# A change to a kernel

A Trainium2 kernel in raw Bass. Each change is traced through the code before it is run; then its result is given, and at the end why.

## The inputs

From the reference program:

~~~python
D_MODEL = 1024
BATCH = 1
SEQ = 512
DEPTH = 2
N_MEM = 256
NORM_EPS = 1e-6
A_HEAD_DIM = 64
A_WIDTH = D_MODEL // 2
A_HEADS = A_WIDTH // A_HEAD_DIM
A_DECAY_LORA = 64
A_ICLR_LORA = 64
A_GATE_LORA = 128
A_COLS = 3 * A_WIDTH + A_DECAY_LORA + A_ICLR_LORA + A_GATE_LORA
A_GN_EPS = 64e-5
B_HEAD_DIM = 64
B_WIDTH = D_MODEL // 2
B_HEADS = B_WIDTH // B_HEAD_DIM
B_COLS = 4 * B_WIDTH
RET_CHUNK = 128
ROPE_BASE = 10000.0
HYB_COLS = A_COLS + B_COLS
C_HEAD_DIM = 64
C_V_DIM = 2 * C_HEAD_DIM
C_HEADS = D_MODEL // C_V_DIM
Q_BLOCK = 128
REL_BUCKETS = 32
REL_MAX_DIST = 128
X_HEADS = 4
X_HEAD_DIM = D_MODEL // X_HEADS
D_FF = 4 * D_MODEL
N_EVEN = (DEPTH + 1) // 2
N_ODD = DEPTH // 2
MEM_LEN = 256
EPS = 1e-6
NEG_INF = -1e30
FORCE_SCORE = 1e4
POOL_WIDTH = D_MODEL // 2
POOL_WINDOWS = (2, 4, 8, 16)
POOL_GROUPS = len(POOL_WINDOWS)
POOL_GROUP_DIM = POOL_WIDTH // POOL_GROUPS
DN_WIDTH = D_MODEL - POOL_WIDTH
DN_HEAD_DIM = 128
DN_HEADS = DN_WIDTH // DN_HEAD_DIM
def setup_inputs(seed=0):
    out = dict(first_inputs(seed))
    for name, value in second_inputs(seed + 1).items():
        if name != "x":
            out[name + "_2"] = value
    return out
def setup_inputs(seed=0):
    import zlib
    import numpy as np
    out = dict(_drawn_inputs(seed))
    spreads = {}
    factors = {'mem_norm_w': 8.0,
     'norm_cross_w': 8.0,
     'rwkv_w2': 5.689,
     'rwkv_ln_w': 6.351,
     'rwkv_ln_b': 4.937,
     'ret_ln_w': 5.169,
     'diff_lq1': 5.17,
     'diff_lq2': 8.0,
     'diff_ln_w': 6.114,
     'a_o_norm_2': 3.269,
     'c_ln_2': 3.265,
     'c_pe_k_2': 8.0,
     'c_pe_v_2': 2.906,
     'xa_ln_2': 8.0,
     'xa_mem_ln_2': 6.455}
    for name, (base, spread) in spreads.items():
        noise = np.random.default_rng([zlib.crc32(name.encode()), seed]).standard_normal(out[name].shape)
        drawn = base * np.exp(spread * noise) if base else spread * noise
        out[name] = jnp.asarray(drawn.astype(out[name].dtype))
    for name, factor in factors.items():
        out[name] = (out[name] * factor).astype(out[name].dtype)
    return out
~~~

## The kernel

This version passes the check below. Parts that the changes do not touch are left out, as marked.

~~~python
from contextlib import ExitStack, contextmanager
from functools import partial
import math
import numpy as np
import concourse.bass as bass
from concourse import mybir
F32 = mybir.dt.float32
F32R = mybir.dt.float32r
ACT = mybir.ActivationFunctionType
ALU = mybir.AluOpType
AX = mybir.AxisListType
P = 128
# ... lines 13 to 18 left out
FF = 4 * D
# ... lines 20 to 25 left out
SPLIT = 2
# ... lines 27 to 37 left out
def mlp_blocks(w1, w2, layer):
    G = FF // 512
# ... lines 40 to 84 left out
    out, at = {}, 0
# ... lines 86 to 89 left out
def constants():
# ... lines 91 to 93 left out
    row, col = (i % CH)[:, None], np.arange(CH)[None, :]
# ... lines 95 to 144 left out
        self.sem, self.total, self.base = sem, 0, 0
# ... lines 146 to 148 left out
    def at(self, n):
        return self.base + n
# ... lines 151 to 157 left out
        sb = lambda name, shape, dt=F32: ctx.enter_context(nc.sbuf_tensor(name, shape, dt))
        self.ps = ctx.enter_context(nc.psum_tensor("ps", [P, 8, 512], F32))
        self.hT = sb("hT", [P, KD, T])
        self.raw = [sb(f"w_raw{s}", [P, BW]) for s in range(RAW)]
        self.whi = [sb(f"w_hi{s}", [P, BW], F32R) for s in range(SPLIT)]
        self.wlo = [sb(f"w_lo{s}", [P, BW], F32R) for s in range(SPLIT)]
# ... lines 164 to 170 left out
        self.before = self.tri[:, 0, :]
# ... lines 172 to 177 left out
        self.tile_done = self.counter("linear_tile_done")
# ... lines 179 to 186 left out
        at = self.vec_at[name][0] + col
# ... lines 188 to 191 left out
            def sb(name, shape, dt=F32):
                self.uses[name] = self.uses.get(name, 0) + 1
                name = name if self.uses[name] == 1 else f"{name}_{self.uses[name]}"
                return ctx.enter_context(self.nc.sbuf_tensor(name, shape, dt, side=side))
# ... lines 196 to 253 left out
def linear(c, name, x_hi, x_lo, n_tok, forms, act_evac=None, dve_evac=None, norm=None, side=None, tables=None, beside=None, start=None):
# ... lines 255 to 279 left out
    with c.stage("linear_tile_taken", "linear_tile_scaled") as (block, taken, scaled):
# ... lines 281 to 302 left out
        def _(pe):
            for i, ((b, _, _), (form, w, t0, n)) in enumerate(zip(blocks, shapes)):
                pe.wait_ge(c.lo_made.sem, b + 1)
                whi = c.whi[b % SPLIT][:, 0:KD * w].rearrange("p (k w) -> p k w", k=KD)
                wlo = c.wlo[b % SPLIT][:, 0:KD * w].rearrange("p (k w) -> p k w", k=KD)
# ... lines 308 to 384 left out
        self.c, self.sums, self.dim, self.eps = c, sums, dim, eps
        self.var, self.std, self.r, self.half, self.rstd = (col[:, i, :] for i in range(5))
        self.summed, self.var_ready, self.root_ready, self.step, self.ready = \
# ... lines 388 to 392 left out
        c, r, half, step = self.c, self.r, self.half, self.step
# ... lines 394 to 401 left out
    def __init__(self, c, name, sums, dim, eps, col, turn=0):
        self.c, self.sums, self.dim, self.eps, self.turn = c, sums, dim, eps, turn
        self.var, self.std, self.r, self.half, self.rstd = col
        open_signal = c.counter if turn else c.begin
        self.var_ready, self.root_ready, self.step = (open_signal(f"{name}_{part}") for part in ("var_ready", "root_ready", "root_step"))
# ... lines 407 to 418 left out
class Parts:
    def __init__(self, c, src, weight, hi, lo, name="x"):
        self.c, self.src, self.weight, self.hi, self.lo = c, src, weight, hi, lo
        self.hi_ready, self.lo_ready = c.begin(f"{name}_hi_ready"), c.begin(f"{name}_lo_ready")
# ... lines 423 to 426 left out
        hi = self.hi[:, k, :].bitcast(F32)
# ... lines 428 to 435 left out
    def wait_lo(self, pe, k):
        pe.wait_ge(self.lo_ready.sem, self.lo_ready.at(k + 1))
# ... lines 438 to 441 left out
        sb = self.scope.__enter__()
# ... lines 443 to 454 left out
        hi, lo, self.both = self.room
# ... lines 456 to 466 left out
class Squares:
    def __init__(self, c):
        self.c, self.scope = c, c.memory("right")
        self.room = self.scope.__enter__()("a_square", [P, 3, T])
        self.total = self.room[:, 0, :]
        self.made, self.added = c.begin("square_ready"), c.begin("square_added")
# ... lines 473 to 476 left out
    def square(self, act, k):
        if k >= 3:
            act.wait_ge(self.added.sem, self.added.at(k - 2))
        act.activation(self.place(k), self.c.hT[:, k, :], ACT.Square).then_inc(self.made.sem, self.made.up())
    def add(self, dve, k):
        dve.wait_ge(self.made.sem, self.made.at(k + 1))
        self.c.link(dve, dve.tensor_tensor(self.total, self.total, self.place(k), ALU.add), self.added)
class Added:
# ... lines 485 to 499 left out
    def act(self, act, i):
        added = self.tiles_taken
        for t in (2 * i, 2 * i + 1):
            if t < Ahead.EARLY:
                act.wait_ge(added.sem, added.at(t + 1))
                self.ahead.hi_part(act, t)
                self.ahead.squares.square(act, t)
class Norm:
    POOL, plan = 3, None
    def __init__(self, c, src, n_tok, weight, out_hi, out_lo, buf, col, source=None, row=None, ahead=None):
        self.late, self.row, self.ahead = row is not None, row, ahead
        self.c, self.src, self.weight, self.hi, self.lo, self.buf, self.source = c, src, weight, out_hi, out_lo, buf, source
# ... lines 512 to 515 left out
        self.landed, self.square, self.added, self.spread, self.normed, self.hi_ready, self.lo_pool, self.lo_dve = \
# ... lines 517 to 534 left out
    def sums(self, pe, added=KD - 1):
        pe.wait_ge(self.added.sem, self.added.at(added))
# ... lines 537 to 544 left out
    def lo_part(self, eng, k, done):
        eng.wait_ge(self.hi_ready.sem, self.hi_ready.at(k + 1))
        eng.tensor_tensor(self.lo[:, k, :], self.buf[:, k, 0:self.n_tok], self.hi[:, k, :].bitcast(F32), ALU.subtract).then_inc(done.sem, done.up())
# ... lines 548 to 568 left out
    def late_row(self, act):
        act.wait_ge(self.spread.sem, self.spread.at(1))
        act.activation(self.row, self.c.ps[:, 5, 0:self.n_tok], ACT.Copy).then_inc(self.row_ready.sem, self.row_ready.up())
# ... lines 572 to 638 left out
class SquaredNorm(Norm):
    def __init__(self, c, ahead, col, row):
        super().__init__(c, c.hT, T, None, ahead.hi, ahead.lo, ahead.squares.room, col, row=row, ahead=ahead)
        self.tiles_taken = c.counter("linear_tile_taken")
    def square_last(self, act):
        act.wait_ge(self.added.sem, self.added.at(0))
        act.activation(self.buf[:, 1, :], self.src[:, KD - 1, :], ACT.Square).then_inc(self.square.sem, self.square.up())
    def add_last(self, dve):
        dve.wait_ge(self.square.sem, self.square.at(1))
        dve.tensor_tensor(self.buf[:, 0, :], self.buf[:, 0, :], self.buf[:, 1, :], ALU.add).then_inc(self.added.sem, self.added.up())
# ... lines 649 to 653 left out
class FinalNorm:
# ... lines 655 to 658 left out
        self.squared, self.added, self.summed, self.spread, self.applied, self.stored = \
# ... lines 660 to 664 left out
    def square(self, act, k):
        act.wait_ge(self.residual.sem, self.sum_taken(k))
        if k >= 3:
            act.wait_ge(self.added.sem, self.added.at(k - 2))
        act.activation(self.place(k), self.c.hT[:, k, :], ACT.Square).then_inc(self.squared.sem, self.squared.up())
    def add(self, dve, k):
        total = self.place(0)
        dve.wait_ge(self.squared.sem, self.squared.at(k + 1))
        self.c.link(dve, dve.tensor_tensor(total, total, self.place(k), ALU.add), self.added)
    def finish_pe(self, pe, banks_free):
        c = self.c
        banks_free(pe)
        pe.wait_ge(self.added.sem, self.added.at(KD - 1))
        for p in range(NT):
            mm = pe.matmul(c.ps[:, 0, p:p + 1], self.place(0)[:, P * p:P * p + P], c.ones[:, 0:1], start=True, stop=True)
        mm.then_inc(self.summed.sem, self.summed.up())
        pe.wait_ge(self.roots.step.sem, self.roots.step.at(4))
        for p in range(NT):
            mm = pe.matmul(c.ps[:, 1, P * p:P * p + P], self.roots.rstd[:, p:p + 1].broadcast_to([P, P]), c.ident, start=True, stop=True)
        mm.then_inc(self.spread.sem, self.spread.up())
# ... lines 685 to 700 left out
class DoubleNorm(Norm):
    def __init__(self, c, n_tok, first_weight, ahead, buf, buf2, col, row, row1):
        super().__init__(c, c.hT, n_tok, None, ahead.hi, ahead.lo, buf, col, row=row, ahead=ahead)
# ... lines 704 to 706 left out
        self.cols = [[col[:, 5 * m + i, 0:n] for i in range(5)] for m in range(2)]
# ... lines 708 to 718 left out
    def late_row(self, act):
        act.wait_ge(self.spread.sem, self.spread.at(1))
        act.activation(self.row, self.c.ps[:, 5, 0:self.n_tok], ACT.Copy).then_inc(self.row_ready.sem, self.row_ready.up())
# ... lines 722 to 736 left out
    def late_products(self, pe, t):
        n = self.n_tok // P
        if t == 2:
            pe.wait_ge(self.added.sem, self.added.at(2 * (KD - 1)))
# ... lines 741 to 762 left out
        self.c, self.src, self.hi, self.lo = c, src, hi, lo
# ... lines 764 to 773 left out
HT = T // 2
FIRST, SECOND = slice(0, HT), slice(HT, T)
class MixedTokens:
    def __init__(self, c, x_hi, x_lo, sb, scratch):
        self.c, self.x = c, scratch
        self.t_hi, self.t_lo = ([sb(f"mlp_t_{part}{i}", [P, 4, HT], F32R)[:, :, :] for i in range(3)] for part in ("hi", "lo"))
        self.scaled, self.made, self.hi_ready, self.lo_ready = (c.begin(n) for n in ("scaled", "tokens_mixed", "mixed_hi_ready", "mixed_lo_ready"))
        low, high = slice(0, 4), slice(4, 8)
        self.t1, self.t3, self.t2, self.t4 = (scratch[:, k, q] for k, q in ((low, FIRST), (low, SECOND), (high, SECOND), (high, FIRST)))
        self.kept = [self.t1, self.t3, self.t2, self.t4]
# ... lines 784 to 795 left out
    def mix_others(self, dve):
# ... lines 797 to 802 left out
        self.mix(dve, self.t4, self.t4, self.t2)
    def hi_part(self, act, n):
        act.wait_ge(self.made.sem, self.made.at(n + 1))
        act.activation(self.parts[n][0], self.kept[n], ACT.Copy).then_inc(self.hi_ready.sem, self.hi_ready.up())
    def lo_part(self, dve, n):
        dve.wait_ge(self.hi_ready.sem, self.hi_ready.at(n + 1))
        dve.tensor_tensor(self.parts[n][1], self.kept[n], self.parts[n][0].bitcast(F32), ALU.subtract).then_inc(self.lo_ready.sem, self.lo_ready.up())
def mlp(c, name, following=None, final=None):
    G = FF // 512
    blocks = c.where[name]
    b0, off0, _ = blocks[0]
    tile0 = c.tile_done.total
    ends = [2, 4]
    for g in range(G - 1):
# ... lines 817 to 823 stand in the diff
        norm = SquaredNorm(c, c.ahead, sb("norm_col", [P, 5, NT]), sb("norm_row", [P, T])[:, :])
        room = sb("mlp_u", [P, 8, T])
# ... lines 826 to 833 stand in the diff
                (block, relu_ready, u_ready, u_hi_ready, u_lo_ready, sum_taken, step_hi, step_lo, weights_mixed, copied, added):
            norm.emit(block)
            mixed = MixedTokens(c, x_hi, x_lo, sb, room)
# ... lines 837 to 845 stand in the diff
            raw_quarter = lambda n, i: c.raw[(b0 + n) % RAW][:, BW // 2 * i:BW // 2 * i + BW // 2].rearrange("p (k w) -> p k w", w=HT)
# ... lines 847 to 853 stand in the diff
                    for g in (1, 2):
                        group(g, lambda f: (f(g + 2) - f(g)) * turn + f(g))
                for signal, n in counts:
                    signal.up(n, G - 1)
            @block.sync
            def _(sp):
                with sp.Fori(0, G - 1) as g:
                    for j in range(4):
# ... lines 862 to 864 left out
                c.loaded += 4 * (G - 1)
                c.load_ahead(sp, blocks[-1][0] + 1 + RAW)
            def weights_landed(eng, at, n):
                b = b0 + n(1)
                eng.wait_ge(c.landed[b % RAW].sem, at(lambda g: 16 * ((b0 + n(g)) // RAW + 1)))
            @block.scalar
            def _(act):
                def hi_part(at, n):
                    b = b0 + n(1)
                    weights_landed(act, at, n)
                    act.wait_ge(c.tile_done.sem, at(lambda g: c.tiles_end[b0 + n(g) - SPLIT]))
                    act.activation(c.whi[b % SPLIT][:, :], c.raw[b % RAW][:, :], ACT.Copy).then_inc(c.hi_made.sem, 1)
# ... lines 877 to 884 stand in the diff
                        act.wait_ge(c.tile_done.sem, at(lambda g: tile0 + ends[4 * g + s // 2]))
                    else:
                        act.wait_ge(c.tile_done.sem, at(lambda g: tile0 + ends[4 * g + 1] + (1, 3, 4)[s - 4]))
                    act.activation(slot_half(c.whi, s), source, ACT.Copy).then_inc(step_hi.sem if s < SMALL else c.hi_made.sem, 1)
                def u_part(h, at, shift, p):
                    act.wait_ge(relu_ready.sem, at(lambda g: relu_ready.at(4 * (g + shift) + p + 1)))
                    x, hi = (pieces[p][0], u_place(u_hi, p, h)) if shift else (u[:, p, :], u_hi[0][:, p, :])
# ... lines 892 to 897 stand in the diff
                    if g == 0:
                        u_part(0, at, 0, 0)
                        u_part(0, at, 0, 1)
                    step_part(at, 2)
                    step_part(at, 3)
                    if g == 0:
# ... lines 904 to 919 stand in the diff
                    u_part(g + 1, at, 1, 2)
                    u_part(g + 1, at, 1, 3)
                norm.square_last(act)
                c.make_hi(act, b0 + 1, BW)
                mixed.scale(act, range(4), norm.parts.weight)
                norm.roots.root(act)
                mixed.scale(act, range(4, 8), norm.parts.weight)
                mixed.hi_part(act, 0)
# ... lines 928 to 934 stand in the diff
                c.make_hi(act, b0 + 4 * G - 1, BW)
                for n in range(2):
                    if n == 1 and b0 + 4 * G < len(c.blocks):
                        c.make_hi(act, b0 + 4 * G, c.blocks[b0 + 4 * G][2])
                    if ahead:
                        if n == 0:
                            ahead.wait_combined(act)
                        for k in ((0, 1, 2), (3, 4, 5, 6))[n]:
                            act.wait_ge(sum_taken.sem, sum_taken.at(8 * (G - 1) + k + 1))
                            ahead.hi_part(act, k)
                if ending:
                    for k in range(KD):
                        ending.square(act, k)
                    ending.finish_act(act)
            @block.vector
            def _(dve):
                def lo_part(at, n):
                    b = b0 + n(1)
                    dve.wait_ge(c.hi_made.sem, at(lambda g: b0 + n(g) + 1))
                    dve.tensor_tensor(c.wlo[b % SPLIT][:, :], c.raw[b % RAW][:, :],
                                      c.whi[b % SPLIT][:, :].bitcast(F32), ALU.subtract).then_inc(c.lo_made.sem, 1)
                def mix(at, n, out, a, b, op):
                    if n:
                        dve.wait_ge(weights_mixed.sem, at(lambda g: weights_mixed.at(4 * g + n)))
                    if n >= 2:
                        dve.wait_ge(step_lo.sem, at(lambda g: step_lo.at(SMALL * g + (1, 2)[n - 2])))
                    dve.tensor_tensor(out, a, b, op).then_inc(weights_mixed.sem, 1)
                def step_part(at, s):
                    *_, sources = factors(2)
                    if s < SMALL:
                        dve.wait_ge(step_hi.sem, at(lambda g: step_hi.at(SMALL * g + s + 1)))
                    else:
                        dve.wait_ge(c.hi_made.sem, at(lambda g: b0 + 4 * g + s - 2))
                    dve.tensor_tensor(slot_half(c.wlo, s), sources[s][0], slot_half(c.whi, s).bitcast(F32), ALU.subtract) \
                       .then_inc(step_lo.sem if s < SMALL else c.lo_made.sem, 1)
# ... lines 970 to 984 stand in the diff
                    dve.tensor_tensor(lo, x, hi.bitcast(F32), ALU.subtract).then_inc(u_lo_ready.sem, 1)
                def sum_part(at, t, ends_at):
                    dve.wait_ge(c.tile_done.sem, at(lambda g: tile0 + ends_at(g) + t + 1))
                    dve.tensor_tensor(c.hT[:, t, :], c.hT[:, t, :], c.ps[:, 4 + t % 4, :], ALU.add).then_inc(sum_taken.sem, 1)
                def group(g, at):
                    a11, a12, a21, a22, _ = factors(2)
                    weights_landed(dve, at, lambda g: 4 * g + 2)
                    weights_landed(dve, at, lambda g: 4 * g + 3)
                    if g:
                        dve.wait_ge(weights_mixed.sem, at(lambda g: weights_mixed.at(4 * g)))
                    mix(at, 0, s1, a21, a22, ALU.add)
                    mix(at, 1, a21, a11, a21, ALU.subtract)
                    step_part(at, 0)
                    step_part(at, 1)
                    if g == 0:
                        relu_tile(2)
                        relu_tile(3)
                    mix(at, 2, a11, s1, a11, ALU.subtract)
                    if g:
# ... lines 1004 to 1037 stand in the diff
                    u_part(g + 1, at, 1, 2)
                    u_part(g + 1, at, 1, 3)
                    for t in range(4):
                        sum_part(at, t, lambda g: ends[4 * g + 3])
                norm.add_last(dve)
                c.make_lo(dve, b0 + 1, BW)
                mixed.mix_first(dve)
                norm.roots.refine(dve)
                mixed.mix_others(dve)
                for n in range(3):
                    mixed.lo_part(dve, n)
                dve.wait_ge(norm.row_ready.sem, norm.row_ready.at(1))
# ... lines 1050 to 1056 stand in the diff
                for t in range(4, 8):
                    sum_part(lambda f: f(G - 1), t, lambda g: ends[4 * g - 1])
                c.make_lo(dve, b0 + 4 * G - 1, BW)
                if ahead:
                    ahead.combine(dve)
                for t in range(8):
                    if t == 4 and b0 + 4 * G < len(c.blocks):
                        c.make_lo(dve, b0 + 4 * G, c.blocks[b0 + 4 * G][2])
                    if ahead and t:
                        ahead.lo_part(dve, t - 1)
                    sum_part(lambda f: f(0), t, lambda g: ends[4 * G - 3])
                    if ending and t >= 2:
                        ending.add(dve, t - 1)
# ... lines 1070 to 1073 left out
            def _(pe):
# ... lines 1075 to 1078 left out
                def hidden_first():
                    at = lambda f: f(0)
                    for j in range(2):
                        whi, wlo = weights(at, lambda g: j, KD)
                        for i in range(2):
# ... lines 1084 to 1086 left out
                            for k in range(KD):
                                if t == 0:
                                    norm.parts.wait_hi(pe, k)
                                pe.matmul(c.ps[:, t, :], whi[:, k, cols], x_hi[:, k, :], start=k == 0, stop=False)
                                pe.matmul(c.ps[:, t, :], wlo[:, k, cols], x_hi[:, k, :], start=False, stop=False)
                                if t == 0:
                                    norm.parts.wait_lo(pe, k)
                                mm = pe.matmul(c.ps[:, t, :], whi[:, k, cols], x_lo[:, k, :], start=False, stop=k == KD - 1)
                            mm.then_inc(c.tile_done.sem, 1)
                            norm.late_products(pe, t)
                def hidden(g, at):
                    for s, (_, _, x) in enumerate(steps):
                        if s < SMALL:
# ... lines 1100 to 1124 stand in the diff
                        whi, wlo = weights(at, lambda g: n(g) + j, 4)
                        if j == 0:
                            pe.wait_ge(u_lo_ready.sem, at(lambda g: u_lo_ready.at(4 * g + 4)))
                        for i in range(4):
                            if j:
                                pe.wait_ge(sum_taken.sem, at(lambda g: sum_taken.at(8 * g + i + 1)))
                            elif before:
                                pe.wait_ge(sum_taken.sem, at(lambda g: sum_taken.at(8 * g - 4 + i + 1)))
                            cols = slice(P * i, P * i + P)
                            for k in range(4):
                                pe.matmul(c.ps[:, 4 + i, :], whi[:, k, cols], u_hi[g % 2][:, k, :], start=k == 0, stop=False)
                                pe.matmul(c.ps[:, 4 + i, :], whi[:, k, cols], u_lo[g % 2][:, k, :], start=False, stop=False)
                                mm = pe.matmul(c.ps[:, 4 + i, :], wlo[:, k, cols], u_hi[g % 2][:, k, :], start=False, stop=k == 3)
                            mm.then_inc(c.tile_done.sem, 1)
                def group(g, at):
                    hidden(g, at)
                    back(g, at, lambda g: 4 * g + 4, g > 0)
                hidden_first()
                groups(pe, group, [])
# ... lines 1144 to 1150 stand in the diff
                    ending.finish_sp(sp)
    c.close_chain()
    c.ahead.squares.close()
    if following:
        c.ahead = ahead
    else:
        c.ahead.close()
def tile_evac(dst, scale=1.0):
# ... lines 1159 to 1161 left out
class QuarterNorm(Norm):
# ... lines 1163 to 1178 left out
        self.square, self.added = self.tile_squared, self.tile_added
    def start(self):
        super().start()
        self.square, self.added = self.tile_squared, self.tile_added
# ... lines 1183 to 1215 left out
    def lo_quarters(self, which, dve):
        for n in which:
            src, hi, lo = self.places[n]
            dve.wait_ge(self.parts_hi.sem, self.parts_hi.at(n + 1))
            dve.tensor_tensor(lo, src, hi.bitcast(F32), ALU.subtract).then_inc(self.parts_lo.sem, self.parts_lo.up())
# ... lines 1221 to 1240 left out
def linear_by_quarters(c, name, quarters, out, tiles_taken, kv_tiles):
# ... lines 1242 to 1247 left out
    steps = [(0, 0, "b11"), (0, 1, "b21"), (1, 0, "t2"), (1, 1, "t3"), (0, 0, "t4"), (1, 0, "t1"), (1, 1, "b22")]
    operands = quarters.operands
    s1 = [quarters.x22, quarters.x11]
    first_product, sums = quarters.x12[:, 0:2, :], [quarters.x12[:, 2:4, :], quarters.x21[:, 0:2, :], quarters.x21[:, 2:4, :]]
    with c.stage("step_hi_made", "step_lo_made", "weights_mixed", "copied", "products_added") as (block, step_hi, step_lo, weights_mixed, copied, added):
        quarter = lambda b, i: c.raw[b % RAW][:, BW // 2 * i:BW // 2 * i + BW // 2].rearrange("p (k w) -> p k w", w=HT)
        half = lambda w, n, s: w[(tops[n] + steps[s][0]) % SPLIT][:, BW // 2 * steps[s][1]:BW // 2 * steps[s][1] + BW // 2].rearrange("p (k w) -> p k w", w=HT)
        product = lambda n, s: c.ps[:, 4 * (n % 2) + s % 4, :].rearrange("p (i q) -> p i q", q=HT)
# ... lines 1256 to 1258 left out
        def factors(n):
            a11, a12, a21, a22 = quarter(tops[n], 0), quarter(tops[n], 1), quarter(tops[n] + 1, 0), quarter(tops[n] + 1, 1)
# ... lines 1261 to 1271 left out
        def _(act):
            def step_part(n, s):
                source, mixes = factors(n)[-1][s]
                if mixes:
                    act.wait_ge(weights_mixed.sem, weights_mixed.at(4 * n + mixes))
                else:
                    landed(act, tops[n] + 1)
                if s in (2, 3):
                    act.wait_ge(c.tile_done.sem, base + 7 * n - (3 - s) if n else c.tiles_end[tops[0] - 1])
                else:
                    act.wait_ge(c.tile_done.sem, base + 7 * n + (1, 3, 4)[s - 4])
                done = step_hi if s < 6 else c.hi_made
                act.activation(half(c.whi, n, s), source, ACT.Copy).then_inc(done.sem, done.up() if s < 6 else 1)
            quarters.hi_quarters((6,), act)
            for n in range(units):
                step_part(n, 2)
                step_part(n, 3)
                if n:
                    act.wait_ge(added.sem, added.at(7 * n))
                else:
                    act.wait_ge(quarters.parts_lo.sem, quarters.parts_lo.at(5))
                act.wait_ge(c.tile_done.sem, base + 7 * n + 1)
                act.activation(first_product, product(n, 0), ACT.Copy).then_inc(copied.sem, copied.up())
# ... lines 1295 to 1300 left out
        def _(dve):
            def mix(n, i, out, a, b, op):
                if i:
                    dve.wait_ge(weights_mixed.sem, weights_mixed.at(4 * n + i))
                if i >= 2:
                    dve.wait_ge(c.lo_made.sem, tops[n] + 1)
                dve.tensor_tensor(out, a, b, op).then_inc(weights_mixed.sem, weights_mixed.up())
            def step_part(n, s):
                if s < 6:
                    dve.wait_ge(step_hi.sem, step_hi.at(4 * n + s - 1))
                else:
                    dve.wait_ge(c.hi_made.sem, tops[n] + 2)
                done = step_lo if s < 6 else c.lo_made
                dve.tensor_tensor(half(c.wlo, n, s), factors(n)[-1][s][0], half(c.whi, n, s).bitcast(F32), ALU.subtract) \
                   .then_inc(done.sem, done.up() if s < 6 else 1)
            def add(n, out, a, s, known=0):
                dve.wait_ge(c.tile_done.sem, base + 7 * n + s + 1)
                if known:
                    dve.wait_ge(added.sem, added.at(7 * n + known))
                dve.tensor_tensor(out, a, product(n, s), ALU.add).then_inc(added.sem, added.up())
            def first_mixes(n):
                a11, _, a21, a22, _ = factors(n)
# ... lines 1323 to 1329 left out
            for n in range(units):
                a11, a12, _, _, _ = factors(n)
# ... lines 1332 to 1337 left out
                dve.wait_ge(copied.sem, copied.at(n + 1))
                add(n, corner(n, 0), first_product, 1)
                if n:
                    dve.wait_ge(added.sem, added.at(7 * n))
# ... lines 1342 to 1360 left out
        def _(pe):
            for n in range(units):
                for s, (_, _, x) in enumerate(steps):
                    if s in (0, 1, 6):
                        pe.wait_ge(c.lo_made.sem, tops[n] + (2 if s == 6 else 1))
                    else:
                        pe.wait_ge(step_lo.sem, step_lo.at(4 * n + s - 1))
                    if s == 4:
                        pe.wait_ge(copied.sem, copied.at(n + 1))
                    elif s > 4:
                        pe.wait_ge(added.sem, added.at(7 * n + s - 4))
                    if n == 0 and s < 4:
                        pe.wait_ge(tiles_taken.sem, tiles_taken.at(kv_tiles - 3 + s))
                    if n == 0:
                        pe.wait_ge(quarters.parts_lo.sem, quarters.parts_lo.at(quarters.order.index(x) + 1))
                    whi, wlo = half(c.whi, n, s), half(c.wlo, n, s)
                    hi, lo = operands[x]
# ... lines 1378 to 1384 left out
                    mm.then_inc(c.tile_done.sem, c.tile_done.up())
def output_and_cross(c, sb, out_name, y, cross):
# ... lines 1387 to 1419 left out
    added = Added(c, c.ahead)
# ... lines 1421 to 1425 left out
        self.hi, self.lo_pool, self.lo_dve = norm.hi_ready.total, norm.lo_pool.total, norm.lo_dve.total
# ... lines 1427 to 1477 left out
        S = lambda n: c.ps[:, n % 2, :].rearrange("p (i m) -> p i m", m=M)
# ... lines 1479 to 1742 left out
def diff_core(c, sb, qT, kT, v, y, bias, neg_lam, gain, H):
# ... lines 1744 to 1751 left out
    sums, col = sb("d_sums", [P, NT * H]), sb("d_col", [P, 5, NT * H])
# ... lines 1753 to 1925 left out
def invert(c, W, aT, t, tT, am, x, multiply, mask, units):
    U, LEVELS = 4, 5
    steps = U * LEVELS
# ... lines 1929 to 2016 left out
class RwkvKeys:
    def __init__(self, c, sb, sh, a, kk, lw, cum, e, f, lora, rest, chunk_decay, mixed, tables):
        self.c, self.sh, self.k, self.gd, self.a, self.kk, self.lw, self.cum, self.e, self.f = c, sh, sh[:, 4:8, :], sh[:, 13, :], a, kk, lw, cum, e, f
        self.lora, self.rest, self.chunk_decay, self.mixed, self.tables = lora, rest, chunk_decay, mixed, tables
# ... lines 2021 to 2057 left out
    def act(self, act, i):
        c, sigmoid, mixed = self.c, self.sigmoid, self.mixed
# ... lines 2060 to 2064 left out
        elif i in (1, 2):
# ... lines 2066 to 2088 left out
        c, step, exp_ready = self.c, self.step, self.exp_ready
# ... lines 2090 to 2115 left out
def rwkv_mixer(c, y):
    y_a = y[:, 0:4, :]
    with c.memory() as sb:
# ... lines 2119 to 2127 left out
        with c.memory() as sb2:
            x_hi, x_lo = sb2("r_x_hi", [P, KD, T], F32R), sb2("r_x_lo", [P, KD, T], F32R)
            PAD = 2
            pad, stay, rest = sb2("r_pad", [P, PAD, T + 1]), sb2("r_stay", [P, 14]), sb2("r_rest", [P, 4])
            order = [12, 13, *range(4, 12), *range(0, 4)]
            edge_set, mixed = c.begin("edge_set"), c.begin("mixed")
# ... lines 2134 to 2186 left out
def rwkv_tokens(c, keys, r, k, v, tok_a, tok_b, tok_k, tok_v):
    mixed, product = keys.mixed, tok_k
# ... lines 2189 to 2245 left out
def rwkv_chunks(c, sb, r, k, a, kk, tok_a, tok_b, tok_k, tok_v, chunk_decay, work, spare, free):
    H = 8
# ... lines 2248 to 2268 left out
    def mask(dve, n, done, masked):
        dve.wait_ge(done.sem, done.at(n + 1))
        dst = kinds[n // NT][3][n % NT].rearrange("p (b i) t -> p b i t", b=2)
        product = c.ps[:, 4 + 2 * (n % 2):6 + 2 * (n % 2), 0:4 * CH].rearrange("p b (i t) -> p b i t", t=CH)
# ... lines 2273 to 2323 left out
    with c.stage("ws_done", "u_ready", "delta_done", "decayed", "state_ready", "carried_done", "y_done", "carried_taken", "y_ready") as \
            (block, ws_done, u_ready, delta_done, decay_done, state_ready, carried_done, y_done, carried_taken, y_ready):
        @block.tensor
        def _(pe):
            def own_update(n):
                _, p, i, half = chunks[n]
                for h, j, rows, cols in heads:
                    pe.matmul(c.ps[rows, 2 + n % 2, CH * j:CH * j + CH], tok_k[half, p, cols], tok_v[half, p, cols], start=j == 0, stop=False,
                              skip_group_check=True)
            own_update(0)
            for n, p, i, half in chunks:
# ... lines 2335 to 2347 left out
                if n < last:
                    for h, j, rows, cols in heads:
                        mm = pe.matmul(c.ps[rows, 2 + i, CH * j:CH * j + CH], tok_b[half, p, cols], u[i][half, cols], start=False, stop=True,
                                       skip_group_check=True)
# ... lines 2352 to 2438 left out
def retention_mixer(c, y_b, early, gate_done):
    H = 8
    with c.memory() as sb:
# ... lines 2442 to 2470 left out
        sums, col = sb("t_sums", [P, NT, H]), sb("t_col", [P, NT, 5, H])
# ... lines 2472 to 2474 left out
        with c.stage("scores_done", "weighted", "update_done", "faded", "state_ready", "state_set", "o_done", "square_ready", "sum_ready", "normed", "turned", "gated") as \
# ... lines 2476 to 2478 left out
            def _(pe):
# ... lines 2480 to 2490 left out
                def output(p):
# ... lines 2492 to 2497 left out
                    for j in range(4):
                        if p:
                            pe.matmul(c.ps[:, 4 + p % 2, P * j:P * j + P], qx[:, j, tok], state[:, p - 1, j, :], start=True, stop=False,
                                      skip_group_check=True)
                        for h, _, _, cols in (heads[2 * j], heads[2 * j + 1]):
                            mm = pe.matmul(c.ps[:, 4 + p % 2, cols], weighted[p % 2][:, h, :], v[:, p, cols], start=p == 0, stop=True,
                                           skip_group_check=True)
# ... lines 2505 to 2584 left out
class Pooling:
    PAD = 16
    def __init__(self, c, y_pool, u, s1, s2, inv, edge, w, norm):
        self.c, self.x, self.u, self.s1, self.s2, self.inv, self.edge, self.w, self.norm = c, y_pool, u, s1, s2, inv, edge, w, norm
        self.tables = Tables(c, "nsa_tables_landed", (inv[:, :, :], "pool_inv"), (w[:, :, :], "pool_w"))
        self.step, self.x_ready, self.done, self.scaled = (c.begin(n) for n in ("step", "x_ready", "y_done", "scaled"))
# ... lines 2591 to 2604 left out
    def dve(self, dve, i):
        c, step, PAD, taken = self.c, self.step, self.PAD, self.c.signals["linear_tile_taken"]
        u, s1, s2 = self.u, self.s1, self.s2
# ... lines 2608 to 2626 left out
def pool_delta_mixer(c, y):
    H, W = 4, 4
    y_dn = y[:, 4:8, :]
    with c.memory() as sb:
# ... lines 2631 to 2634 left out
        with c.memory() as sb2:
            x_hi, x_lo = c.ahead.hi, c.ahead.lo
            RING, PAD = 3, Pooling.PAD
            pad = sb2("g_pad", [P, RING, W - 1 + T])
            u, sums = sb2("p_u", [P, 4, PAD + T]), sb2("p_sums", [P, 2 * 4 * (PAD + T)])
            s1, s2 = (sums[:, 4 * (PAD + T) * n:4 * (PAD + T) * (n + 1)].rearrange("p (g t) -> p g t", g=4) for n in range(2))
            inv, edge, pool_w = sb2("p_inv", [P, 4, PAD]), sb2("p_edge", [P, 4, PAD]), sb2("p_w", [P, 4, P])
            row = sb2("norm_row", [P, 2, T])
# ... lines 2643 to 2707 left out
def delta_prepare(c, sb, ab, q, k, v, d, d_beta, tok_w, tok_v, tok_k, chunk_decay, carry, q_root):
    H, N = 4, T // CH
# ... lines 2710 to 2714 left out
    cols, root_cols = sb("g_cols", [P, 3 * 16 + H * N]), sb("g_roots", [P, 5, 32])
# ... lines 2716 to 2840 left out
def delta_chunks(c, sb, work, q, tT, attnT, u0, wT, tok_w, tok_v, tok_k, chunk_decay, carry, q_root, o_buf, gate, y):
    H = 4
# ... lines 2843 to 2872 left out
    square, sums, col = sb("g_square", [P, 2, 2, P]), sb("g_sums", [P, 2 * T // CH]), sb("g_o_col", [P, 5, 2 * T // CH])
# ... lines 2874 to 2884 left out
        at = lambda hh: slice(P * hh, P * hh + P)
# ... lines 2886 to 3041 left out
class Compressed:
# ... lines 3043 to 3047 left out
        self.row = NSA_HEADS * N_CMP
        self.room = sb("n_cprob", [P, NT * self.row + CH])
# ... lines 3050 to 3098 left out
        elif i in (8, 9):
# ... lines 3100 to 3135 left out
        elif i in (8, 9):
# ... lines 3137 to 3140 left out
    def dve(self, dve, i):
        c, step = self.c, self.step
# ... lines 3143 to 3145 left out
        elif i == 6:
            self.bias_table.wait(dve)
            for m in range(2):
                x, top = self.by_head[:, H2 * m:H2 * m + H2, :], self.top[:, H2 * m:H2 * m + H2]
                logit = self.prob[:, 2 * self.row * m:2 * self.row * m + 2 * self.row].rearrange("p (t s k) -> p s t k", t=2, s=2)
                product = c.ps[:, 4 + 2 * m:6 + 2 * m, 0:self.row].rearrange("p s (t k) -> p s t k", t=2)
# ... lines 3152 to 3173 left out
        elif i in (8, 9):
# ... lines 3175 to 3178 left out
def nsa_core(c, sb, q, ks, kw, vs, vw, gates, cprobT, cv, slots, dist, inv_slope):
    units = [(j, i) for j in range(NSA_HEADS // 2) for i in range(NT)]
    last = len(units) - 1
    pieces = [(s, m) for m in range(2) for s in range(2)]
# ... lines 3183 to 3185 left out
    at = lambda s, m: slice(2 * m + s, 2 * m + s + 1)
# ... lines 3187 to 3337 left out
        steps = [
            lambda: hybrid(c, rwkv_retention_mixer, "hyb_out", cross(0, "mem", "mem_norm_w", 0, "norm_cross_w", 0, "norm_mlp_w")),
            lambda: mlp(c, "mlp0", (lambda k: c.v("norm_mix_w", KD + k),)),
            lambda: diff_mixer(c, cross(1, "mem", "mem_norm_w", 0, "norm_cross_w", KD, "norm_mlp_w")),
            lambda: mlp(c, "mlp1", (None, (vectors("final_norm_w"), vectors("a_ln_2")))),
            lambda: hybrid(c, pool_delta_mixer, "a_out", cross(2, "mem_2", "xa_mem_ln_2", 0, "xa_ln_2", 0, "ff_ln_2")),
# ... lines 3344 to 3347 left out
        for step in steps[stop] if isinstance(stop, slice) else steps[:stop]:
# ... lines 3349 to 3352 left out
        for name, layer, row, nk, col, n, padded in blocks:
# ... lines 3354 to 3359 left out
    cols = []
# ... lines 3361 to 3403 left out
~~~

## The check

Each version is built for the chip and then run in the instruction-level simulator with its race detector on. The run must end, and the outputs must be finite and agree with the reference within bounds. A version can fail by a data race, a semaphore race, a deadlock, NaN or inf, wrong values, a read of memory that it has not written, or a refusal by the build. The simulator fills memory that was never written with NaN and refuses most reads of bytes that still belong to an earlier tile.

## Change 1, to the kernel above

~~~diff
--- before.py
+++ after.py
@@ -817,7 +817,8 @@
         ends += [ends[-1] + n for n in (5, 7, 11, 15)]
     ends += [ends[-1] + n for n in (4, 8)]
     c.tiles_end += [tile0 + n for n in ends]
-    steps = [(0, 0, "b11"), (0, 1, "b21"), (1, 0, "t2"), (1, 1, "t3"), (0, 0, "t4"), (1, 0, "t1"), (1, 1, "b22")]
+    steps = [(0, 0, "b11"), (0, 1, "b21"), (1, 0, "t2"), (1, 1, "t1"), (0, 0, "t3"), (1, 0, "b22"), (1, 1, "t4")]
+    bank = [0, 1, 0, 2, 0, 2, 0]
     SMALL = 5
     with c.memory() as sb:
         x_hi, x_lo = c.ahead.hi, c.ahead.lo
@@ -826,8 +827,7 @@
         u = room[:, 0:4, :]
         u_hi, u_lo = ([sb(f"mlp_u_{part}{i}", [P, 4, T], F32R) for i in range(2)] for part in ("hi", "lo"))
         s1 = room[:, 4:8, SECOND]
-        first_product = sb("mlp_product", [P, 2, HT])
-        sums = [sb("mlp_sum", [P, 2, HT])[:, :, :], room[:, 4:6, FIRST], room[:, 6:8, FIRST]]
+        partial_sums = [sb("mlp_product", [P, 2, HT])[:, :, :], sb("mlp_sum", [P, 2, HT])[:, :, :], room[:, 4:6, FIRST]]
         stream = c.dram["weights"][off0:off0 + len(blocks) * P * BW].rearrange("(b p w) -> b p w", p=P, w=BW)
         with c.stage("relu_ready", "u_ready", "u_hi_ready", "u_lo_ready", "sum_taken", "step_hi_made", "step_lo_made", "weights_mixed",
                      "copied", "products_added") as \
@@ -837,9 +837,9 @@
             ahead = Ahead(c, *following, place=c.ahead) if following else None
             ending = FinalNorm(c, norm, *final[:1], sum_taken, 8 * (G - 1), *final[1:]) if final else None
             whole = [(u[:, t, :], norm.row) for t in range(4)]
-            corners = [(slice(0, 2), FIRST), (slice(2, 4), FIRST), (slice(2, 4), SECOND), (slice(0, 2), SECOND)]
+            corners = [(slice(0, 2), FIRST), (slice(2, 4), SECOND), (slice(0, 2), SECOND), (slice(2, 4), FIRST)]
             pieces = [(u[:, rows, cols], bc(norm.row[:, cols], 1, 2)) for rows, cols in corners]
-            product = lambda s: c.ps[:, s % 4, :].rearrange("p (i q) -> p i q", q=HT)
+            product = lambda s: c.ps[:, bank[s], :].rearrange("p (i q) -> p i q", q=HT)
             def u_place(part, p, h):
                 rows, cols = corners[p]
                 return part[h % 2][:, rows, cols]
@@ -847,7 +847,7 @@
             slot_half = lambda w, s: w[(b0 + steps[s][0]) % SPLIT][:, BW // 2 * steps[s][1]:BW // 2 * steps[s][1] + BW // 2].rearrange("p (k w) -> p k w", w=HT)
             def factors(n):
                 a11, a12, a21, a22 = raw_quarter(n, 0), raw_quarter(n, 1), raw_quarter(n + 1, 0), raw_quarter(n + 1, 1)
-                return a11, a12, a21, a22, [(a11, 0), (a12, 0), (a11, 3), (a21, 2), (a22, 0), (s1, 1), (a12, 4)]
+                return a11, a12, a21, a22, [(a11, 0), (a12, 0), (a11, 3), (s1, 1), (a21, 2), (a12, 4), (a22, 1)]
             def groups(eng, group, counts):
                 group(0, lambda f: f(0))
                 with eng.Fori(0, (G - 2) // 2) as turn:
@@ -877,8 +877,8 @@
                 def step_part(at, s):
                     *_, sources = factors(2)
                     source, mixed_before = sources[s]
-                    if s in (0, 1, 4):
-                        weights_landed(act, at, lambda g: 4 * g + (3 if s == 4 else 2))
+                    if s < 2:
+                        weights_landed(act, at, lambda g: 4 * g + 2)
                     else:
                         act.wait_ge(weights_mixed.sem, at(lambda g: weights_mixed.at(4 * g + mixed_before)))
                     if s < 4:
@@ -892,6 +892,9 @@
                     act.activation(x, x, ACT.Square).then_inc(u_ready.sem, 1)
                     act.wait_ge(u_ready.sem, at(lambda g: u_ready.at(4 * (g + shift) + p + 1)))
                     act.activation(hi, x, ACT.Copy).then_inc(u_hi_ready.sem, 1)
+                def copy(at, step):
+                    act.wait_ge(c.tile_done.sem, at(lambda g: tile0 + ends[4 * g + 1] + step + 1))
+                    act.activation(partial_sums[(0, 2, 3).index(step)], product(step), ACT.Copy).then_inc(copied.sem, 1)
                 def group(g, at):
                     step_part(at, 0)
                     step_part(at, 1)
@@ -904,16 +907,17 @@
                         act.wait_ge(c.tile_done.sem, tile0 + 4)
                         mixed.hi_part(act, 3)
                     if g:
-                        act.wait_ge(added.sem, at(lambda g: added.at(7 * g)))
-                    act.wait_ge(c.tile_done.sem, at(lambda g: tile0 + ends[4 * g + 1] + 1))
-                    act.activation(first_product[:, :, :], product(0), ACT.Copy).then_inc(copied.sem, 1)
+                        act.wait_ge(added.sem, at(lambda g: added.at(3 * g)))
+                    copy(at, 0)
                     step_part(at, 4)
                     if g == 0:
                         u_part(0, at, 0, 2)
                         u_part(0, at, 0, 3)
+                    copy(at, 2)
                     step_part(at, 5)
+                    copy(at, 3)
+                    step_part(at, 6)
                     u_part(g + 1, at, 1, 0)
-                    step_part(at, 6)
                     hi_part(at, lambda g: 4 * g + 4)
                     u_part(g + 1, at, 1, 1)
                     hi_part(at, lambda g: 4 * g + 5)
@@ -928,7 +932,7 @@
                 mixed.hi_part(act, 1)
                 norm.late_row(act)
                 mixed.hi_part(act, 2)
-                groups(act, group, [(step_hi, SMALL), (copied, 1)])
+                groups(act, group, [(step_hi, SMALL), (copied, 3)])
                 u_ready.up(4, G)
                 u_hi_ready.up(4, G)
                 c.make_hi(act, b0 + 4 * G - 2, BW)
@@ -970,15 +974,17 @@
                 def relu_tile(t):
                     dve.wait_ge(c.tile_done.sem, tile0 + t + 1)
                     dve.scalar_tensor_tensor(whole[t][0], c.ps[:, t, :], 0.0, whole[t][1], ALU.max, ALU.mult).then_inc(relu_ready.sem, 1)
-                def add(at, n, out, a, b, step, known=0):
+                def add_part(at, p, kept, step):
+                    x, row = pieces[p]
+                    dve.wait_ge(copied.sem, at(lambda g: copied.at(3 * g + kept + 1)))
                     dve.wait_ge(c.tile_done.sem, at(lambda g: tile0 + ends[4 * g + 1] + step + 1))
-                    if known:
-                        dve.wait_ge(added.sem, at(lambda g: added.at(7 * g + known)))
-                    dve.tensor_tensor(out, a, b, ALU.add).then_inc(added.sem, 1)
-                def relu_part(at, p):
-                    x, row = pieces[p]
-                    dve.wait_ge(added.sem, at(lambda g: added.at(7 * g + (1, 4, 5, 7)[p])))
+                    dve.tensor_tensor(x, partial_sums[kept], product(step), ALU.add).then_inc(added.sem, 1)
+                    dve.wait_ge(added.sem, at(lambda g: added.at(3 * g + p + 1)))
                     dve.scalar_tensor_tensor(x, x, 0.0, row, ALU.max, ALU.mult).then_inc(relu_ready.sem, 1)
+                def last_part(at):
+                    x, row = pieces[3]
+                    dve.wait_ge(c.tile_done.sem, at(lambda g: tile0 + ends[4 * g + 1] + 7))
+                    dve.scalar_tensor_tensor(x, product(6), 0.0, row, ALU.max, ALU.mult).then_inc(relu_ready.sem, 1)
                 def u_part(h, at, shift, p):
                     dve.wait_ge(u_hi_ready.sem, at(lambda g: u_hi_ready.at(4 * (g + shift) + p + 1)))
                     x, hi, lo = (pieces[p][0], u_place(u_hi, p, h), u_place(u_lo, p, h)) if shift else (u[:, p, :], u_hi[0][:, p, :], u_lo[0][:, p, :])
@@ -1004,34 +1010,21 @@
                         for t in range(4, 8):
                             sum_part(at, t, lambda g: ends[4 * g - 1])
                     step_part(at, 2)
+                    step_part(at, 3)
                     mix(at, 3, a12, a12, a11, ALU.subtract)
-                    step_part(at, 3)
+                    step_part(at, 4)
                     if g == 0:
                         mixed.lo_part(dve, 3)
-                    step_part(at, 4)
-                    if g == 0:
                         for t in range(4):
                             u_part(0, at, 0, t)
                     dve.wait_ge(u_lo_ready.sem, at(lambda g: u_lo_ready.at(4 * g + 4)))
-                    dve.wait_ge(copied.sem, at(lambda g: copied.at(g + 1)))
-                    add(at, 0, pieces[0][0], first_product[:, :, :], product(1), 1)
-                    relu_part(at, 0)
-                    if g:
-                        dve.wait_ge(added.sem, at(lambda g: added.at(7 * g)))
-                    add(at, 1, sums[0], first_product[:, :, :], product(2), 2)
+                    add_part(at, 0, 0, 1)
                     step_part(at, 5)
-                    if g == 0:
-                        dve.wait_ge(mixed.lo_ready.sem, mixed.lo_ready.at(4))
-                    add(at, 2, sums[1], sums[0], product(3), 3, 2)
                     step_part(at, 6)
-                    add(at, 3, pieces[1][0], sums[1], product(4), 4, 3)
-                    relu_part(at, 1)
+                    add_part(at, 1, 2, 4)
                     lo_part(at, lambda g: 4 * g + 4)
-                    add(at, 4, pieces[2][0], sums[1], product(5), 5)
-                    add(at, 5, sums[2], sums[0], product(5), 5)
-                    relu_part(at, 2)
-                    add(at, 6, pieces[3][0], sums[2], product(6), 6, 6)
-                    relu_part(at, 3)
+                    add_part(at, 2, 1, 5)
+                    last_part(at)
                     u_part(g + 1, at, 1, 0)
                     u_part(g + 1, at, 1, 1)
                     lo_part(at, lambda g: 4 * g + 5)
@@ -1050,7 +1043,7 @@
                 dve.wait_ge(mixed.lo_ready.sem, mixed.lo_ready.at(3))
                 relu_tile(0)
                 relu_tile(1)
-                groups(dve, group, [(weights_mixed, 4), (step_lo, SMALL), (added, 7)])
+                groups(dve, group, [(weights_mixed, 4), (step_lo, SMALL), (added, 3)])
                 for signal, n in ((relu_ready, 4), (u_lo_ready, 4), (sum_taken, 8)):
                     signal.up(n, G)
                 c.make_lo(dve, b0 + 4 * G - 2, BW)
@@ -1100,25 +1093,26 @@
                             pe.wait_ge(step_lo.sem, at(lambda g: step_lo.at(SMALL * g + s + 1)))
                         else:
                             pe.wait_ge(c.lo_made.sem, at(lambda g: b0 + 4 * g + s - 2))
-                        if g == 0 and s < 4:
-                            pe.wait_ge(relu_ready.sem, relu_ready.at(s + 1))
+                        if g == 0 and s in (0, 1, 3):
+                            pe.wait_ge(relu_ready.sem, relu_ready.at(bank[s] + 1))
                         elif s == 0:
-                            pe.wait_ge(added.sem, at(lambda g: added.at(7 * g)))
-                        elif s == 4:
-                            pe.wait_ge(copied.sem, at(lambda g: copied.at(g + 1)))
-                        elif s > 4:
-                            pe.wait_ge(added.sem, at(lambda g: added.at(7 * g + s - 4)))
+                            pe.wait_ge(relu_ready.sem, at(lambda g: relu_ready.at(4 * g + 4)))
+                        elif s in (2, 4, 5):
+                            pe.wait_ge(copied.sem, at(lambda g: copied.at(3 * g + (2, 4, 5).index(s) + 1)))
+                        elif s == 6:
+                            pe.wait_ge(added.sem, at(lambda g: added.at(3 * g + 2)))
                         if g == 0 and x in ("t1", "t2", "t3", "t4"):
                             pe.wait_ge(mixed.lo_ready.sem, mixed.lo_ready.at({"t1": 1, "t3": 2, "t2": 3, "t4": 4}[x]))
                         whi, wlo = slot_half(c.whi, s), slot_half(c.wlo, s)
                         hi, lo = mixed.operands[x]
+                        opens = s in (0, 1, 3)
                         for i in range(2):
-                            out = c.ps[:, s % 4, HT * i:HT * i + HT]
+                            out = c.ps[:, bank[s], HT * i:HT * i + HT]
                             cols = slice(P * i, P * i + P)
                             for k in range(4):
-                                pe.matmul(out, whi[:, k, cols], hi[:, k, :], start=k == 0, stop=False)
-                                pe.matmul(out, wlo[:, k, cols], hi[:, k, :], start=False, stop=False)
-                                mm = pe.matmul(out, whi[:, k, cols], lo[:, k, :], start=False, stop=k == 3)
+                                pe.matmul(out, whi[:, k, cols], hi[:, k, :], start=opens and i == 0 and k == 0, stop=False, skip_group_check=True)
+                                pe.matmul(out, wlo[:, k, cols], hi[:, k, :], start=False, stop=False, skip_group_check=True)
+                                mm = pe.matmul(out, whi[:, k, cols], lo[:, k, :], start=False, stop=k == 3, skip_group_check=True)
                         mm.then_inc(c.tile_done.sem, 1)
                 def back(g, at, n, before):
                     for j in range(2):
@@ -1144,7 +1138,7 @@
                 c.tile_done.up(ends[-1])
                 back(G - 1, lambda f: f(G - 1), lambda g: 4 * g + 2, True)
                 if ending:
-                    ending.finish_pe(pe, lambda pe: pe.wait_ge(added.sem, added.at(7 * (G - 1))))
+                    ending.finish_pe(pe, lambda pe: pe.wait_ge(relu_ready.sem, relu_ready.at(4 * G)))
             if ending:
                 @block.sync
                 def _(sp):
~~~

### Trace

**Step 1. The diff in order.**
- `steps`: the same slot halves, with operands reordered to b11, b21, t2, t1, t3, b22, t4. A new `bank = [0, 1, 0, 2, 0, 2, 0]`.
- Buffers: `first_product` and `sums` become `partial_sums`: `mlp_product`, `mlp_sum`, `room[:, 4:6, FIRST]`.
- `corners` reordered; `product(s)` reads `bank[s]`; `factors` sources reordered.
- ACT: the landing wait stays only for s < 2; new `copy`, three per group; step 6 moves ahead of `u_part(g + 1, at, 1, 0)`; `copied` counts 3.
- DVE: `add`/`relu_part` become `add_part`/`last_part`; `added` counts 3; the wait on `mixed.lo_ready.at(4)` goes.
- PE: new waits, new banks, accumulation across steps, `start` only where `opens and i == 0 and k == 0`.
- `ending.finish_pe` waits on `relu_ready.at(4 * G)`.

**Step 2. Is the algebra still right?** The mixes give s1 = a21+a22, a21 = a11-a21, a11 = s1-a11, a12 = a12-a11. Call the old products P1 = a11·b11, P2 = a12·b21, P6 = (mixed a11)·t2, P7 = (mixed a21)·t3, P4 = a22·t4, P5 = s1·t1, P3 = (mixed a12)·b22. The old results are P1+P2, P1+P6+P7+P4, P1+P6+P7+P5 and P1+P6+P5+P3.
In the new code bank 0 holds P1, then P1+P6, then +P7, then +P4. Bank 1 holds P2. Bank 2 holds P5, then P5+P3. `copy` keeps P1, P1+P6 and P5. `add_part(at, 0, 0, 1)` gives P1+P2. `add_part(at, 1, 2, 4)` gives P5+(P1+P6+P7) at rows 2:4 SECOND. `add_part(at, 2, 1, 5)` gives (P1+P6)+(P5+P3) at rows 0:2 SECOND. `last_part` gives P1+P6+P7+P4 at rows 2:4 FIRST. All four match the old corners.

**Step 3. Do the written bits carry this?** In steps 0, 1 and 3 the one start at i = 0 clears the bits of the whole 2 KiB bank, as the Trainium skill's PSUM page states. The i = 1 columns then find clear bits and overwrite. Steps 2, 4, 5 and 6 have no start, find the bits set and add. No other start touches banks 0 and 2 within a group, since `back` uses banks 4 to 7. Values come out right.

**Step 4. Weight slots.** `ends` runs 2, 4, 9, 11, 15, 19. For g = 0 the base is tile 4. Step 4 reuses half (0,0) after base+1, step 5 reuses (1,0) after base+3, and step 6 reuses (1,1) after base+4. These are steps 0, 2 and 3, the former users. For g = 1, `ends[4]` = 15 and `ends[5]` = 19 free the two slots as before.
The removed landing wait for a22 is replaced by `weights_mixed.at(4 * g + 1)`. DVE signals that after both `weights_landed` calls and mix 0, so the DMA is ordered transitively. s1 is overwritten by the next mix 0 only after DVE `step_part(at, 3)` has waited for ACT's `step_hi`.

**Step 5. PSUM banks, between engines.** Step 2 writes bank 0 after `copied` 3g+1, step 4 after 3g+2. Step 5 writes bank 2 after 3g+3. Step 6 writes bank 0 after `added` 3g+2, which follows the read of `product(4)`. Step 0 of group 1 waits for `relu_ready` 8, meaning 4 from the whole tiles and 4 from group 0, so `last_part` has read bank 0. In group 0, steps 0, 1 and 3 wait for `relu_ready` 1, 2 and 3, the reads of those banks. The final wait 4G equals 4 + 4(G-1). Both ACT and DVE are legal readers of PSUM, and all these writes go to fp32 SBUF.

**Step 6. Can the queues block each other?** In group 0, ACT does step 4, `copy` 2 (needs base+3), step 5, `copy` 3 (base+4), step 6. DVE does steps 2, 3, mix 3, step 4, then `add_part` 0 (needs `copied` 1 and base+2), steps 5 and 6, then `add_part` 1 (base+5). PE step 4 needs `step_lo` 5 and `copied` 2, both available by then. PE step 6 waits for `add_part` 1, whose inputs need only step 4 and `copy` 3. ACT `u_part(g + 1, at, 1, 0)` needs `add_part` 0, and DVE's `lo_part` for 4g+4 needs ACT's `hi_part` after it. No cycle appears.

**Step 7. Reuse of the partial buffers in later groups.** ACT waits for `added.at(3 * g)` before `copy(at, 0)`. That count covers all three `add_part` reads of the previous group, so the three buffers are free for groups 1 to G-2. Group 0 has no such wait: who held the buffers before it?

**Step 8. First trip of `partial_sums[2]`.** `mlp_product` and `mlp_sum` are fresh. `room[:, 4:6, FIRST]` is not: `MixedTokens(c, x_hi, x_lo, sb, room)` sets t4 = `scratch[:, 4:8, FIRST]`, and `kept[3]` is t4. Its last reader is `mixed.lo_part(dve, 3)`, a DVE subtract of `kept[3]`, which signals `lo_ready` 4. The old code wrote this region on DVE, after that read and after `dve.wait_ge(mixed.lo_ready.sem, mixed.lo_ready.at(4))`. Now ACT writes it in `copy(at, 3)`.
What does `copy(at, 3)` wait for? Only tile base+4, PE step 3. PE step 3 waits for `step_lo` 4, `relu_ready` 3 and, for "t1", `lo_ready` 1. Step 2 before it needed `lo_ready` 3. Count 4 is awaited only at PE step 6, for "t4", which is later.
Earlier on ACT, `hi_part(act, 3)` orders only ACT's own read of t4. `step_part(at, 5)` needs `weights_mixed` 4 and base+3. DVE signals `weights_mixed` 4 in mix 3, which precedes `step_part(at, 4)` and `mixed.lo_part(dve, 3)` on its queue. `u_part(0, at, 0, 2)` and 3 wait for `relu_ready`, signalled earlier still. `copy(at, 2)` needs base+3.
So every chain into `copy(at, 3)` leaves DVE at or before mix 3. DVE's read of t4 at rows 4:6, FIRST comes after mix 3, and nothing orders it with ACT's write of the same bytes. The overlap is real: rows 4 and 5, columns 0 to 255, all partitions.

**Step 9. Remaining places.** `add_part` writes into `u` only after `u_lo_ready` 4g+4, and `last_part` follows on the same queue, so the old values of `u` are consumed. s1 shares bytes with t2, whose low part is covered by the wait for `lo_ready` 3. These close.

**Step 10. Weighing.** The arithmetic, banks and queue order hold. One fault remains: in group 0, ACT's `copy(at, 3)` into `room[:, 4:6, FIRST]` against DVE's `mixed.lo_part(dve, 3)` reading t4. In practice the read may well come first, so values may be right, but a detector that follows semaphore order should report the write as unordered. The forecast is a data race.

Verdict before the run: it fails with a data race (chance of passing: 7 in 100).

### Result

The version failed with a data race.

~~~text
RaceCondition: Single-core race (core 0)
WRITE(mlp_u) without proper synchronization with prior op READ(mlp_u) which is DVE instruction #549, but this WRITE is only synchronized with DVE instructions through #547.
Prior Instruction I-7280 : DVE TensorTensor wait:S[mixed_hi_ready]>=11 out=[dt.float32r@a_x_lo_set+256:[[4096, 128], [512, 4], [1, 256]]] in=[dt.float32@mlp_u_set+2048:[[4096, 128], [512, 4], [1, 256]], dt.float32@a_x_hi_set+256:[[4096, 128], [512, 4], [1, 256]]] op=AluOpType.subtract  update:S[mixed_lo_ready]++1
Current Instruction I-6981 : ACT Activation wait:S[linear_tile_done]>=88 out=[dt.float32@mlp_u_set+2048:[[4096, 128], [512, 2], [1, 256]]] in=[dt.float32@ps_set+1024:[[4096, 128], [1, 512]], 0, 1, 0] func=ActivationFunctionType.Copy  update:S[copied]++1
~~~

## Trying a fix

Step 8 found this fault. The READ is DVE instruction #549, `mixed.lo_part(dve, 3)`, which raises `mixed_lo_ready`; the WRITE is ACT's `copy(at, 3)`, ordered only through DVE #547. ACT needs the wait for `mixed.lo_ready.at(4)` in group 0.

~~~diff
--- before.py
+++ after.py
@@ -916,4 +916,6 @@
                     copy(at, 2)
                     step_part(at, 5)
+                    if g == 0:
+                        act.wait_ge(mixed.lo_ready.sem, mixed.lo_ready.at(4))
                     copy(at, 3)
                     step_part(at, 6)
~~~

Count 4 is raised by the DVE read itself, so ACT's write is now ordered after it. That read needs only `step_hi` 5 and `mixed_hi_ready` 4, both signalled by ACT before the new wait, so no cycle forms. Later groups are ordered by `added.at(3 * g)`. The remaining risk is a second fault hidden behind this one, likely in lines left out or in the PSUM accumulation across steps. Chance of passing: 87 in 100.

The patched version passed the check.

The run confirms that the wait orders the read of `t4` before `copy(at, 3)`; the patched version was not run on a chip. The patch cures the fault, and in group 0 alone gives up an overlap of that copy with the read. Moving `mixed.lo_part(dve, 3)` ahead of mix 3 would by the code also order the two, through the wait for `weights_mixed` 4 in ACT's `step_part(at, 5)`; that was not run. "needs only" is too narrow: earlier waits on DVE's queue, such as those in `relu_tile`, also precede the read.

## Why change 1 failed

The deciding rule, from the Trainium skill's architecture page, is that engines run in parallel and are ordered only by semaphores. Before the change the read of `t4` and the write over it were both on DVE, and that queue also waited for the read's own count. A chip could compute a wrong low part of `t4` if ACT came first. How often it would was not measured.

The trace in hindsight. The forecast was right, and step 8 decided it: its last DVE point known to ACT, mix 3, agrees with the message's gap between #547 and #549, with `step_part(at, 4)` between them. Its overlap of rows 4 and 5, columns 0 to 255, matches offset 2048 with the write's two rows of 256.

Step 7 had rightly left group 0 open. The patched version differs from the failing one only by the added wait and passes, so the algebra, accumulation bits, bank order and absence of a cycle argued in steps 2 to 6 stand in the simulator.

To carry over. When a write into a reused scratch region moves to another engine, list the region's previous readers and follow the new engine's waits back on every trip, the first included, because a wait that protected the old writer does not move with it.
